# A change to a kernel

A Trainium2 kernel in raw Bass for eight cores. Each change is traced through the code before it is run; then its result is given, and at the end why.

## The inputs

From the reference program:

~~~python
D_MODEL = 2048
BATCH = 1
SEQ = 512
DEPTH = 1
D_RNN = 2048
RNN_BLOCKS = 16
RNN_BLOCK = D_RNN // RNN_BLOCKS
RNN_CONV = 4
LRU_C = 8.0
D_CONV = 2048
CONF_WIDTH = 31
MEM_LEN = 256
XA_HEADS = 4
XA_HEAD_DIM = D_MODEL // XA_HEADS
N_KEYS = 128
N_EXPERTS = N_KEYS * N_KEYS
PEER_HEADS = 8
PEER_KEY_DIM = 128
PEER_HALF = PEER_KEY_DIM // 2
PEER_TOPK = 16
PEER_HK = PEER_HEADS * PEER_TOPK
PEER_TOKEN_BLOCK = 128
DN_ALPHA = (2 * DEPTH) ** 0.25
DN_BETA = (8 * DEPTH) ** -0.25
LN_EPS = 1e-5
IN_WIDTH = 2 * D_RNN + 2 * D_CONV + 2 * D_MODEL
IN_SPLITS = (D_RNN, 2 * D_RNN, 2 * D_RNN + D_CONV, 2 * D_RNN + 2 * D_CONV, 2 * D_RNN + 2 * D_CONV + D_MODEL)
kernel_name = 'hybrid_rglru_conformer_peer_deepnorm'
~~~

The reference program's inputs, by name, type and shape, before any split over the cores:

~~~text
x: float32 [1, 512, 2048]
mem: float32 [1, 256, 2048]
w_in: float32 [1, 2048, 12288]
b_in: float32 [1, 12288]
rnn_conv_w: float32 [1, 4, 2048]
rnn_conv_b: float32 [1, 2048]
rnn_w_a: float32 [1, 16, 128, 128]
rnn_b_a: float32 [1, 2048]
rnn_w_x: float32 [1, 16, 128, 128]
rnn_b_x: float32 [1, 2048]
rnn_lambda: float32 [1, 2048]
w_rnn_out: float32 [1, 2048, 2048]
conf_dw_w: float32 [1, 31, 2048]
conf_dw_b: float32 [1, 2048]
conf_ln_g: float32 [1, 2048]
conf_ln_b: float32 [1, 2048]
w_conf_out: float32 [1, 2048, 2048]
b_conf_out: float32 [1, 2048]
w_mix_out: float32 [1, 2048, 2048]
ln1_g: float32 [1, 2048]
ln1_b: float32 [1, 2048]
xa_w_q: float32 [1, 2048, 2048]
xa_w_k: float32 [1, 2048, 2048]
xa_w_v: float32 [1, 2048, 2048]
xa_w_o: float32 [1, 2048, 2048]
ln2_g: float32 [1, 2048]
ln2_b: float32 [1, 2048]
peer_w_q: float32 [1, 2048, 1024]
peer_sub_keys: float32 [1, 2, 128, 64]
peer_u: float32 [1, 16384, 2048]
peer_v: float32 [1, 16384, 2048]
ln3_g: float32 [1, 2048]
ln3_b: float32 [1, 2048]
~~~

## The kernel

This version passes the check below. Parts that the changes do not touch are left out, as marked.

~~~python
from contextlib import ExitStack
import concourse.bass as bass
from concourse import mybir
F32 = mybir.dt.float32
F32R = mybir.dt.float32r
U32 = mybir.dt.uint32
ACT = mybir.ActivationFunctionType
ALU = mybir.AluOpType
AX_X = mybir.AxisListType.X
CORES = 8
P = 128
D = 2048
HALF = D // 2
SEQ = 512
OWN = SEQ // CORES
KC = D // P
HK = KC // 2
BANK = 512
M = 256
RNN_K, CONF_K = 4, 31
WIN = 96
HALO = WIN - OWN
HEADS, HD = 4, 512
HC = HD // P
PH, NK, TOPK, PKH = 8, 128, 16, 64
PHH = PH // 2
ALPHA = 2.0 ** 0.25
EPS = 1e-5
GELU_C = 0.7978845608028654
GELU_A = 0.044715
COLS = {}
# ... lines 32 to 36 left out
NCOLS = _n
IDENT, PAIRS, ONES, DIAG, STACK = range(5)
ROWS = ("b_cg", "b_ca", "b_grnn", "b_gconf", "b_out")
LN_ROWS = ("g1", "be1", "g2", "be2", "g3", "be3")
NLN = len(LN_ROWS)
RING, MORE = 7, 6
SLOTS_ALL = RING + MORE
PARTS = PHH
QUADS = OWN // PARTS
QUAD = P // PARTS
GATE_PAIR = 2
GATES = GATE_PAIR * 2 * P
ROOM = 3200
EARLY_DOTS = 8
TAPS = [(h, k) for h in range(2) for k in range(CONF_K)]
TAP_SLOTS = dict(zip(range(2, 11), (10, 7, 8, 4, 7, 7, 7, 7, 5)))
def at(c):
    start = (c % HK) * P + (c // HK) * OWN
    return slice(start, start + OWN)
class Count:
    def __init__(self, sem, known):
        self.sem, self.known, self.values = sem, known, {}
    def mark(self, name):
        assert name not in self.values, name
        self.values[name] = len(self.values) + 1
        return 1
    def at(self, name):
        return self.known[name] if self.known else 1
def mixer_order():
    names = ("cg0", "ca0"), ("cg1", "ca1"), ("gr", "grnn", "gconf", "rnn", "cfo")
    window0, window1, squares = ([(n, k) for n in part for k in range(KC if part is names[2] else HK)] for part in names)
    gr, grnn, gconf, rnn, cfo = (squares[i * KC:(i + 1) * KC] for i in range(5))
    early, late = rnn[:KC - 4], rnn[KC - 4:]
    slots = [window0[6:], gr[:3] + window1[:8], window1[8:], gr[3:9], gr[9:],
             grnn[:6], grnn[6:11], grnn[11:], gconf[:6], gconf[6:11], gconf[11:], early[:6], early[6:11],
             early[11:] + cfo[:5], cfo[5:11], cfo[11:]]
    return window0[:6], slots, late
FIRST, SLOTS, REST = mixer_order()
HEAD_ORDER = (0, 2, 1, 3)
HEAD_CHUNKS = [hd * HC + k for hd in HEAD_ORDER for k in range(HC)]
LATER = [(n, k) for n in ("mix", "q") for k in range(KC)] + [("k", c) for c in HEAD_CHUNKS]
LATER += [(n, k) for n in ("v", "xo", "pq") for k in range(HK if n == "pq" else KC)]
MORE_FROM = REST[0]
def load_order():
    order = FIRST[:2]
    for q, t in enumerate(FIRST[2:]):
        order += [("xw", q), t]
    order += [("xr", 0)]
    for c, tiles in enumerate(SLOTS):
        for i, t in enumerate(tiles):
            order.append(t)
            if i == 1 and c + 1 < KC:
                order.append(("xr", c + 1))
    return order + REST, LATER
def program(nc, dram, known):
    top = ExitStack()
    counts = {}
    with top:
        def sb(name, shape, dt=F32, ctx=top):
            return ctx.enter_context(nc.sbuf_tensor(name, shape, dt))
        def sem(name):
            return top.enter_context(nc.semaphore(name))
        def count(name):
            counts[name] = Count(sem(name), known.get(name) if known else None)
            return counts[name]
        psum = top.enter_context(nc.psum_tensor("psum", [P, 8, BANK], F32))
        def pair(p):
            return psum[:, 2 * p:2 * p + 2, :].rearrange("p b n -> p (b n)")
# ... lines 105 to 122 left out
        gw = sb("lru_gates", [P, GATES], ctx=actx)
        gw_hi, gw_lo = (sb(f"lru_gates_{n}", [P, 2 * P], F32R, actx) for n in ("hi", "lo"))
# ... lines 125 to 166 left out
        t1, t2, gfm = tm
        sp = [cst[:, k * KC:(k + 1) * KC] for k in range(8)]
        *cst_sum, conf_mean, conf_sd = (cstat[:, k * OWN:(k + 1) * OWN] for k in range(4))
        cwq, keys = cwin[:, 0:HALF], cwin[:, HALF:HALF + 2 * NK]
# ... lines 171 to 176 left out
        KEY_BANKS = (0, 1, 6, 0)
        def col(name, k=0):
            return vec[:, COLS[name] + k:COLS[name] + k + 1]
        def slots_of(name, k=0):
            v = vec[:, COLS[name] + k * KC:COLS[name] + (k + 1) * KC]
            return v.unsqueeze(2).to_broadcast([P, KC, OWN])
        def by_slot(v):
            return v.rearrange("p (s t) -> p s t", t=OWN)
        V, A, E, G = count("vector_done"), count("scalar_done"), count("tensor_done"), count("pool_done")
        tile_used = count("tile_used")
        loaded = [sem(f"ring_loaded{i}") for i in range(SLOTS_ALL)]
        vec_in, const_in, mask_in, ln_in, out_sent = (
            sem(n) for n in ("vec_in", "const_in", "mask_in", "norm_rows_in", "out_sent"))
        gw_in = sem("gates_in")
        x96_in = sem("x_window_in")
        xr_half = sem("lru_input_half")
        x_hi_made, x_lo_made = sem("x_hi_made"), sem("x_lo_made")
        w_hi_made, w_lo_made = sem("w_hi_made"), sem("w_lo_made")
        row_in = {n: sem(f"in_{n}") for n in ("b_cg0", "b_cg1", "b_ca0", "b_ca1") + ROWS[2:]}
# ... lines 196 to 199 left out
        before = {}
        turn = list(range(RING))
        for t in order_a + order_b:
# ... lines 203 to 206 left out
            place[t], before[t] = i, last.get(i)
            nth[t] = nth[last[i]] + 1 if i in last else 1
            last[i] = t
        def tile(t):
            return ring[place[t]]
        def in_ring(eng, t):
            eng.wait_ge(loaded[place[t]], 16 * nth[t])
        gathered = [sem(f"gathered{i}") for i in range(SLOTS_ALL)]
        def xown(k):
            return x96[:, (k + 1) * WIN - OWN:(k + 1) * WIN]
        def load_row(eng, name, dst):
            if name[:-1] in row_names:
                src = dram["rows"][ROWS.index(name[:-1])]
                k = int(name[-1])
                for n, start, w in ((OWN, 0, BANK), (HALO, BANK, M)):
                    for b in range(P // n):
                        part = src[k * HALF + b * w:k * HALF + (b + 1) * w]
                        eng.dma_start(dst[b * n:(b + 1) * n, start:start + w], part.unsqueeze(0).to_broadcast([n, w]))\
                           .then_inc(row_in[name], 16)
                return
            src = dram["rows"][ROWS.index(name)]
            for k in range(2):
                eng.dma_start(dst[k * OWN:(k + 1) * OWN, :],
                              src[k * HALF:(k + 1) * HALF].unsqueeze(0).to_broadcast([OWN, HALF]))\
                   .then_inc(row_in[name], 16)
        with nc.Block() as block:
            @block.sync
            def _(sp):
                def load(t):
                    old = before[t]
                    if old is None:
                        if place[t] >= RING:
                            sp.wait_ge(xr_half, 2 * KC)
                    elif old[0] == "xw":
                        sp.wait_ge(x_lo_made, old[1] + 1)
                    elif old[0] == "xr":
                        sp.wait_ge(w_lo_made, 2 * old[1] + 2)
                    else:
                        sp.wait_ge(tile_used.sem, tile_used.at(old))
                    n = dram[t[0]].shape[-1]
                    sp.dma_start(tile(t)[:, 0:n], dram[t[0]][t[1]]).then_inc(loaded[place[t]], 16)
                def load_gates(c):
                    if c:
                        sp.wait_ge(V.sem, V.at(f"gw_lo{c - 1}"))
                    sp.dma_start(gw[:, :], dram["gates_w"][c // GATE_PAIR]).then_inc(gw_in, 16)
                sp.dma_start(x96[:, :], dram["x96"]).then_inc(x96_in, 16)
                for t in order_a:
                    load(t)
                    if t == ("cg0", 1):
                        load_row(sp, "b_cg0", xres)
                        load_row(sp, "b_ca0", gfm)
                    if t == ("xr", 0):
                        sp.dma_start(vec[:, :], dram["vecs"]).then_inc(vec_in, 16)
                        sp.dma_start(mask[:, :], dram["mask"].to_broadcast([P, SEQ])).then_inc(mask_in, 16)
                        sp.dma_start(consts[:, :], dram["consts"]).then_inc(const_in, 16)
                        load_gates(0)
                    if t[0] == "xr" and t[1] and t[1] % GATE_PAIR == 0:
                        load_gates(t[1])
                    if t == ("rnn", KC - 1):
                        sp.wait_ge(xr_half, 2 * KC)
                        sp.dma_start(mem[:, :].rearrange("p (m n) -> p m n", m=2),
                                     dram["mem"].rearrange("(m p) n -> p m n", p=P)).then_inc(mem_in, 16)
                        sp.dma_start(ln_rows[:, :], dram["ln_rows"]).then_inc(ln_in, 16)
                        sp.dma_start(row_pick[:, :], dram["ln_row_pick"]).then_inc(ln_in, 16)
                for t in order_b:
                    load(t)
                    if t == ("pq", 0):
                        sp.dma_start(keys, dram["keys"]).then_inc(keys_in, 16)
                sp.wait_ge(A.sem, A.at("x2_hi"))
                sp.wait_ge(V.sem, V.at("x2_lo"))
                for part, src in enumerate((x2_hi, x2_lo)):
                    for k in range(2):
                        sp.dma_start(x_rows[part * OWN:(part + 1) * OWN, k * HALF:(k + 1) * HALF].bitcast(F32),
                                     src[k * OWN:(k + 1) * OWN, :].bitcast(F32)).then_inc(rows_moved, 16)
                for b in range(2):
                    sp.wait_ge(V.sem, V.at(f"ln3_x{b}"))
                    sp.dma_start(dram["out"][:, b * BANK:(b + 1) * BANK], xres[:, b * BANK:(b + 1) * BANK])\
                      .then_inc(out_sent, 16)
                sp.wait_ge(out_sent, 32)
            @block.gpsimd
            def _(pool):
# ... lines 288 to 296 left out
                for g in range(2 * OWN):
                    if g < OWN and g % QUADS == 0:
                        pool.wait_ge(V.sem, V.at(f"rows{g // QUADS}"))
                    if g < SLOTS_ALL:
                        pool.wait_ge(tile_used.sem, tile_used.at(last[g]))
                    else:
                        old = g - SLOTS_ALL
                        if old < OWN:
                            pool.wait_ge(V.sem, V.at(f"dot{old}_1"))
                        else:
                            pool.wait_ge(E.sem, E.at(f"down{old - OWN}"))
                    t = g % OWN
                    pool.indirect_dma_start(ring[g % SLOTS_ALL][:, :], None, dram["peer_u" if g < OWN else "peer_v"],
                                            bass.IndirectOffsetOnAxis(ap=rows[:, t:t + 1], axis=0))\
                        .then_inc(gathered[g % SLOTS_ALL], 16)
            @block.tensor
            def _(pe):
                def square_tile(p, lhs, t, first, last, w=HALF):
                    in_ring(pe, t)
                    for b in range(w // BANK):
                        for k in range(2):
                            lhs_k = lhs[b][k] if isinstance(lhs, list) else lhs
                            ins = pe.matmul(psum[k * OWN:(k + 1) * OWN, 2 * p + b, :], lhs_k,
                                            tile(t)[:, k * w + b * BANK:k * w + (b + 1) * BANK], start=first, stop=last)
                    ins.then_inc(tile_used.sem, tile_used.mark(t))
                def window_tile(t):
                    in_ring(pe, t)
                    for r in range(2):
                        k = 2 * t[1] + r
                        for b in range(2):
                            for g in range(OWN // HALO):
                                to, own = b * OWN + g * HALO, x96[:, k * WIN + (1 + g) * HALO:k * WIN + (2 + g) * HALO]
                                pe.matmul(win_own[t[0][:2]][to:to + HALO, :], own,
                                          tile(t)[:, r * HALF + b * BANK:r * HALF + (b + 1) * BANK],
                                          start=k == 0, stop=k == KC - 1, tile_position=(0, to))
                        for b in range(P // HALO):
                            ins = pe.matmul(win_halo[t[0][:2]][b * HALO:(b + 1) * HALO, :],
                                            x96[:, k * WIN:k * WIN + HALO],
                                            tile(t)[:, r * HALF + b * M:r * HALF + (b + 1) * M],
                                            start=k == 0, stop=k == KC - 1, tile_position=(0, b * HALO))
                    ins.then_inc(tile_used.sem, tile_used.mark(t))
                def transposes(name, src, p, halves_of=None):
                    for j in range(HK):
                        if halves_of and j % 4 == 0:
                            pe.wait_ge(V.sem, V.at(f"{halves_of}{j // 4}"))
                        ins = pe.transpose(psum[:, 2 * p + j // 4, (j % 4) * P:(j % 4 + 1) * P],
                                           src[:, j * P:(j + 1) * P], square[IDENT])
                    ins.then_inc(E.sem, E.mark(f"T_{name}"))
                def xr(c, s):
                    pe.wait_ge(x_lo_made, 2 * s + 2)
                    if c:
                        pe.wait_ge(V.sem, V.at(f"xp{c - 1}"))
                    pe.wait_ge(w_lo_made, 2 * c + s + 1)
                    for k in range(HK):
                        kk = s * HK + k
                        wh, wl = w_hi[s][:, k * P:(k + 1) * P], w_lo[s][:, k * P:(k + 1) * P]
                        xh, xl = x_hi[:, kk * SEQ:(kk + 1) * SEQ], x_lo[:, kk * SEQ:(kk + 1) * SEQ]
                        pe.matmul(xr_bank, wh, xh, start=kk == 0, stop=False)
                        pe.matmul(xr_bank, wh, xl, start=False, stop=False)
                        ins = pe.matmul(xr_bank, wl, xh, start=False, stop=kk == KC - 1)
                    ins.then_inc(xr_half, 1)
                def lru_gates(c):
                    pe.wait_ge(V.sem, V.at(f"gw_lo{c}"))
                    pe.wait_ge(V.sem, V.at(f"xc_lo{c}"))
                    if c:
                        pe.wait_ge(A.sem, A.at(f"thi{c - 1}"))
                    for j in range(2):
                        wh, wl = gw_hi[:, j * P:(j + 1) * P], gw_lo[:, j * P:(j + 1) * P]
                        pe.matmul(psum[:, 2 + j, :], wh, xc_hi[:, :], start=True, stop=False)
                        pe.matmul(psum[:, 2 + j, :], wh, xc_lo[:, :], start=False, stop=False)
                        ins = pe.matmul(psum[:, 2 + j, :], wl, xc_hi[:, :], start=False, stop=True)
                    ins.then_inc(E.sem, E.mark(f"gates{c}"))
                def window_transposes(k):
                    pe.wait_ge(V.sem, V.at(f"c{k}"))
                    for to, start, matrix in ((win_own["cg"], 0, IDENT), (win_halo["cg"], BANK, DIAG)):
                        for j in range(to.shape[-1] // P):
                            ins = pe.matmul(to[:, j * P:(j + 1) * P], t2[:, start + j * P:start + (j + 1) * P],
                                            square[matrix], start=True, stop=True)
                    ins.then_inc(E.sem, E.mark(f"T_c{k}"))
                def conf_stat(i):
                    pe.wait_ge(V.sem, V.at(f"conf_sum{i}"))
                    pe.matmul(psum[:, 4 + i, 0:OWN], square[ONES], cst_sum[i], start=True, stop=True)\
                      .then_inc(E.sem, E.mark(f"conf_stat{i}"))
                def lru_out(k):
                    pe.wait_ge(V.sem, V.at("gconf"))
                    pe.wait_ge(V.sem, V.at("r_first" if k < HK else f"own{k}"))
                    square_tile(3, hown[:, at(k)], ("rnn", k), k == 0, k == KC - 1)
                pe.wait_ge(x96_in, 16)
                for t in FIRST:
                    window_tile(t)
                for c in range(KC):
                    xr(c, 0)
                    xr(c, 1)
                    if c == 3:
                        window_transposes(1)
                    if c == 5:
                        pe.wait_ge(A.sem, A.at("gr_tm"))
                        pe.wait_ge(V.sem, V.at("gr_tm"))
                        transposes("gr", xres, 3)
                    if c == 12:
                        conf_stat(1)
                    for i, t in enumerate(SLOTS[c]):
                        if i == (len(SLOTS[c]) + 1) // 2:
                            lru_gates(c)
                            if c == 11:
                                conf_stat(0)
                        n, k = t
                        if n in ("cg0", "ca0", "ca1"):
                            window_tile(t)
                        elif n == "cg1":
                            if k == 0:
                                pe.wait_ge(const_in, 16)
                                window_transposes(0)
                                pe.wait_ge(A.sem, A.at("cwin0_1"))
                            window_tile(t)
                        elif n == "cfo":
                            pe.wait_ge(V.sem, V.at("conf_out"))
                            square_tile(2, r1[0][:, at(k)], t, k == 0, k == KC - 1)
                        elif n == "rnn":
                            lru_out(k)
                        else:
                            if n != "gr":
                                taken = "gr_bias" if n == "grnn" else "grnn"
                                pe.wait_ge(V.sem, V.at(taken))
                            square_tile(3, xown(k), t, k == 0, k == KC - 1)
                for t in REST:
                    lru_out(t[1])
                pe.wait_ge(V.sem, V.at("merged"))
                transposes("merged", t1, 2)
                pe.wait_ge(A.sem, A.at("merged_fm"))
                pe.wait_ge(V.sem, V.at("merged_fm"))
                def norm_row(n, i, p):
                    pe.wait_ge(ln_in, 32)
                    row = 2 * (n - 1) + i
                    for b in range(2):
                        ins = pe.matmul(psum[:, 2 * (p + i) + b, :], row_pick[:, row * P:(row + 1) * P],
                                        ln_rows[:, b * BANK:(b + 1) * BANK], start=True, stop=True)
                    ins.then_inc(E.sem, E.mark(f"ln{n}_row{i}"))
                def norm(n, bank, p=None):
                    for i, ready in enumerate((V, A)):
                        if p is not None:
                            norm_row(n, i, p)
                        pe.wait_ge(ready.sem, ready.at(f"ln{n}_sum{i}"))
                        pe.matmul(psum[:, bank, i:i + 1], square[PAIRS], stat[:, i:i + 1], start=True, stop=True)\
                          .then_inc(E.sem, E.mark(f"ln{n}_stat{i}"))
                for k in range(KC):
                    square_tile(3, t2[:, at(k)], ("mix", k), k == 0, k == KC - 1)
                    if k in (5, 7, 9, 11):
                        i = (k - 5) // 2
                        if i >= 2:
                            done = V if i % 2 else A
                            pe.wait_ge(done.sem, done.at(f"mem_t{i - 2}"))
                        pe.wait_ge(mem_in, 16)
# ... lines 450 to 468 left out
                def key_tiles(j):
                    for k in range(HC):
                        c = HEAD_CHUNKS[j * HC + k]
                        square_tile(1 + j % 2, cwq[:, at(c)], ("k", c), k == 0, k == HC - 1)
                def key_transposes(j):
                    pe.wait_ge(A.sem, A.at(f"qk{j}_tm"))
                    pe.wait_ge(V.sem, V.at(f"qk{j}_tm"))
                    if j:
                        pe.wait_ge(A.sem, A.at(f"qk{j - 1}_fm"))
                        pe.wait_ge(V.sem, V.at(f"qk{j - 1}_fm"))
                    transposes(f"qk{j}", qk_tm[j % 2], 0)
                def scores(g):
                    pe.wait_ge(A.sem, A.at(f"qk{2 * g + 1}_fm"))
                    pe.wait_ge(V.sem, V.at(f"qk{2 * g + 1}_fm"))
                    for c in range(KC):
                        for k in range(2):
                            ins = pe.matmul(psum[k * OWN:(k + 1) * OWN, 6 + g, 0:M],
                                            qk_t[2 * g + k][:, at(c)], mem_t[:, c * M:(c + 1) * M],
                                            start=c == 0, stop=c == KC - 1)
                    ins.then_inc(E.sem, E.mark(f"scores{g}"))
                def prob_transposes(g):
                    pe.wait_ge(V.sem, V.at(f"soft{g}"))
                    for m in range(2):
                        ins = pe.transpose(psum[:, 6 + g, m * P:(m + 1) * P],
                                           probs[:, g * M + m * P:g * M + (m + 1) * P], square[IDENT])
                    ins.then_inc(E.sem, E.mark(f"T_p{g}"))
                def p_mem(g):
                    pe.wait_ge(A.sem, A.at(f"p_t{g}"))
                    for i, taken in enumerate((A, V)):
                        if g:
                            pe.wait_ge(taken.sem, taken.at(f"pm{g - 1}_{i}"))
                        for j in range(HK):
                            c = i * HK + j
                            for m in range(2):
                                ins = pe.matmul(pair(1 + i)[:, j * P:(j + 1) * P], mem[:, m * D + c * P:m * D + (c + 1) * P],
                                                p_t[:, g * M + m * P:g * M + (m + 1) * P], start=m == 0, stop=m == 1)
                        ins.then_inc(E.sem, E.mark(f"pm{g}_{i}"))
# ... lines 506 to 549 left out
                def query_tiles(j):
                    for r in range(2):
                        t = ("pq", 2 * j + r)
                        in_ring(pe, t)
                        for q in range(HK):
                            c = HK * r + q
                            for k in range(2):
                                ins = pe.matmul(psum[k * OWN:(k + 1) * OWN, 3 if j else 2, j * P:(j + 1) * P], t2[:, at(c)],
                                                tile(t)[:, q * M + k * P:q * M + (k + 1) * P],
                                                start=c == 0, stop=c == KC - 1)
                        ins.then_inc(tile_used.sem, tile_used.mark(t))
                def query_transposes(parts, taken, name):
                    pe.wait_ge(taken.sem, taken.at(f"pq_tm_{name}"))
                    for j in parts:
                        ins = pe.transpose(psum[:, 5 if j else 4, j * P:(j + 1) * P], t1[:, j * P:(j + 1) * P],
                                           square[IDENT])
                    ins.then_inc(E.sem, E.mark(f"T_pq_{name}"))
                def key_scores(parts, taken, name):
                    pe.wait_ge(keys_in, 16)
                    pe.wait_ge(taken.sem, taken.at(f"pq_fm_{name}"))
                    for j in parts:
                        for k in range(2):
                            ins = pe.matmul(psum[k * OWN:(k + 1) * OWN, KEY_BANKS[j], 0:2 * NK],
                                            pq_fm[:, j * P + k * OWN:j * P + (k + 1) * OWN], keys, start=True, stop=True)
                        ins.then_inc(E.sem, E.mark(f"key_scores{j}"))
                def by_expert(g, wide, name, bank):
                    pe.wait_ge(V.sem, V.at(f"{name}{g}"))
                    for q in range(PARTS):
                        ins = pe.matmul(psum[q * QUAD:(q + 1) * QUAD, bank, g * QUADS:(g + 1) * QUADS], wide[g][:, :],
                                        square[STACK][:, q:OWN:PARTS], start=True, stop=True, tile_position=(0, q * QUAD))
                    ins.then_inc(E.sem, E.mark(f"T_{name}{g}"))
# ... lines 581 to 629 left out
            def _(act):
                def w_his(c, s):
                    in_ring(act, ("xr", c))
                    if c:
                        act.wait_ge(xr_half, 2 * c + s - 1)
                    act.activation(w_hi[s][:, :], tile(("xr", c))[:, s * HALF:(s + 1) * HALF], ACT.Copy)\
                       .then_inc(w_hi_made, 1)
                def window_tanh(k):
                    act.wait_ge(V.sem, V.at(f"cg{k}"))
                    act.activation(t1[:, 0:BANK + M], t1[:, 0:BANK + M], ACT.Tanh, scale=0.5)\
                       .then_inc(A.sem, A.mark(f"th_c{k}"))
                def window_in(k):
                    act.wait_ge(E.sem, E.at(f"T_c{k}"))
                    for i, (n, src, w) in enumerate(((OWN, win_own["cg"], BANK), (HALO, win_halo["cg"], M))):
                        to = HALO if n == OWN else 0
                        win = cwin[:, :].rearrange("p (b j h t) -> p b j h t", b=P // n, h=2, t=WIN)
                        act.activation(win[:, :, :, k, to:to + n],
                                       src.rearrange("p (j b t) -> p b j t", b=P // n, t=n),
                                       ACT.Copy, scale=0.5).then_inc(A.sem, A.mark(f"cwin{k}_{i}"))
                def gates_hi(c):
                    act.wait_ge(gw_in, 16 * (c // GATE_PAIR + 1))
                    if c:
                        act.wait_ge(E.sem, E.at(f"gates{c - 1}"))
                    start = c % GATE_PAIR * 2 * P
                    act.activation(gw_hi[:, :], gw[:, start:start + 2 * P], ACT.Copy).then_inc(A.sem, A.mark(f"gw_hi{c}"))
                def lru_first(c):
                    act.wait_ge(V.sem, V.at(f"xp{c}"))
                    if c:
                        act.wait_ge(V.sem, V.at(f"ix{c - 1}"))
                    act.activation(xc[:, :], xp[:, 0:SEQ], ACT.Identity, scale=col("rnn_w", c),
                                   bias=col("rnn_b", c)).then_inc(A.sem, A.mark(f"conv{c}_0"))
                    act.wait_ge(V.sem, V.at(f"conv{c}_3"))
                    act.activation(xc_hi[:, :], xc[:, :], ACT.Copy).then_inc(A.sem, A.mark(f"xc_hi{c}"))
                def lru_second(c):
                    act.wait_ge(E.sem, E.at(f"gates{c}"))
                    if c:
                        act.wait_ge(V.sem, V.at(f"own{c - 1}"))
                    act.activation(la[:, :], psum[:, 2, :], ACT.Tanh, bias=half_b[:, c:c + 1], scale=0.5)\
                       .then_inc(A.sem, A.mark(f"thr{c}"))
                    act.activation(ix[:, :], psum[:, 3, :], ACT.Tanh, bias=half_b[:, KC + c:KC + c + 1], scale=0.5)\
                       .then_inc(A.sem, A.mark(f"thi{c}"))
                    act.wait_ge(V.sem, V.at(f"la{c}"))
                    act.activation(tv[:, :], la[:, :], ACT.Tanh, scale=decay[:, c:c + 1])\
                       .then_inc(A.sem, A.mark(f"tanh{c}"))
                    act.activation(sq[:, :], la[:, :], ACT.Exp, scale=decay[:, KC + c:KC + c + 1])\
                       .then_inc(A.sem, A.mark(f"a2{c}"))
                    act.activation(av[:, :], la[:, :], ACT.Exp, scale=decay[:, c:c + 1])\
                       .then_inc(A.sem, A.mark(f"a{c}"))
                    act.wait_ge(V.sem, V.at(f"m2{c}"))
                    act.activation(sq[:, :], sq[:, :], ACT.Sqrt, scale=-1.0).then_inc(A.sem, A.mark(f"root{c}"))
                def first_bank(name, dst, p, scale=1.0):
                    act.activation(dst[:, 0:BANK], psum[:, 2 * p, :], ACT.Copy, scale=scale)\
                       .then_inc(A.sem, A.mark(name))
                for q in range(4):
                    in_ring(act, ("xw", q))
                    act.activation(x_hi[:, q * D:(q + 1) * D], tile(("xw", q))[:, :], ACT.Copy).then_inc(x_hi_made, 1)
                for s in range(2):
                    w_his(0, s)
                act.wait_ge(V.sem, V.at("sp_abs"))
                act.activation(sp[0], sp[1], ACT.Exp, scale=-1.0).then_inc(A.sem, A.mark("sp_exp"))
                act.wait_ge(V.sem, V.at("sp_w"))
                act.activation(sp[3], sp[2], ACT.Ln).then_inc(A.sem, A.mark("sp_ln"))
                act.wait_ge(vec_in, 16)
                for c in range(KC):
                    gates_hi(c)
                    if c in (1, 3):
                        window_tanh(c // 2)
                    if c == 5:
                        act.wait_ge(tile_used.sem, tile_used.at(("gr", KC - 1)))
                        first_bank("gr_tm", xres, 3)
                    if c == 6:
                        act.wait_ge(V.sem, V.at("gelu"))
                        load_row(act, "b_grnn", xres)
                    if c == 11:
                        act.wait_ge(V.sem, V.at(f"conv_add1_{CONF_K - 1}"))
                        load_row(act, "b_out", cwq)
                    lru_first(c)
# ... lines 707 to 722 left out
                    if c == 11:
                        act.wait_ge(V.sem, V.at("gconf"))
                        act.dma_start(xres[:, :], dram["x_own"]).then_inc(res_in, 16)
                        act.activation(t2[:, :], t2[:, :], ACT.Tanh, scale=0.5).then_inc(A.sem, A.mark("th_conf"))
                    if c == 12:
                        act.wait_ge(E.sem, E.at("conf_stat1"))
                        act.activation(conf_sd, psum[:, 5, 0:OWN], ACT.Sqrt, bias=eps[:, :])\
                           .then_inc(A.sem, A.mark("conf_sd"))
                        act.wait_ge(V.sem, V.at("conf_affine"))
                        act.activation(r1[1][:, :], r1[0][:, :], ACT.Tanh, scale=0.5)\
                           .then_inc(A.sem, A.mark("conf_tanh"))
                    lru_second(c)
                    if c == 11:
                        act.wait_ge(V.sem, V.at("conf_center"))
                        act.activation(r1[1][:, :], r1[0][:, :], ACT.Square).then_inc(A.sem, A.mark("conf_sq"))
                act.wait_ge(E.sem, E.at("T_merged"))
                first_bank("merged_fm", t2, 2, scale=0.5)
                def norm(name, bank, z, scratch):
                    act.wait_ge(V.sem, V.at(f"{name}_mean"))
                    act.activation(scratch, z, ACT.Square, bias=stat[:, 2:3], accum_out=stat[:, 1:2])\
                       .then_inc(A.sem, A.mark(f"{name}_sum1"))
                    act.wait_ge(E.sem, E.at(f"{name}_stat1"))
                    act.activation(stat[:, 3:4], psum[:, bank, 1:2], ACT.Sqrt, bias=eps[:, :])\
                       .then_inc(A.sem, A.mark(f"{name}_sd"))
                for i in (0, 2):
# ... lines 748 to 758 left out
                def keys_out(j):
                    act.wait_ge(tile_used.sem, tile_used.at(("k", HEAD_CHUNKS[j * HC + HC - 1])))
                    if j >= 2:
                        act.wait_ge(E.sem, E.at(f"T_qk{j - 2}"))
                    first_bank(f"qk{j}_tm", qk_tm[j % 2], 1 + j % 2)
                def keys_in(g):
                    for j in (2 * g, 2 * g + 1):
                        act.wait_ge(E.sem, E.at(f"T_qk{j}"))
                        first_bank(f"qk{j}_fm", qk_t[j], 0)
                def soft_exp(g):
                    act.wait_ge(V.sem, V.at(f"soft_max{g}"))
                    act.activation(probs[:, g * M:(g + 1) * M], psum[:, 6 + g, 0:M], ACT.Exp,
                                   bias=soft[:, 2 + g:3 + g], scale=HD ** -0.5, accum_out=soft[:, 4 + g:5 + g])\
                       .then_inc(A.sem, A.mark(f"soft_exp{g}"))
                def probs_in(g):
                    act.wait_ge(E.sem, E.at(f"T_p{g}"))
                    act.activation(p_t[:, g * M:(g + 1) * M], psum[:, 6 + g, 0:M], ACT.Copy)\
                       .then_inc(A.sem, A.mark(f"p_t{g}"))
                def p_mem_in(g):
                    act.wait_ge(E.sem, E.at(f"pm{g}_0"))
                    act.activation(pm_t[:, g * D:g * D + HALF], pair(1), ACT.Copy).then_inc(A.sem, A.mark(f"pm{g}_0"))
# ... lines 780 to 791 left out
                p_mem_in(1)
                act.wait_ge(tile_used.sem, tile_used.at(("v", HK - 1)))
                first_bank("o_tm", t1, 0)
                act.wait_ge(E.sem, E.at("T_o0"))
# ... lines 796 to 801 left out
                act.activation(pick[:, :].rearrange("p (t m) -> p t m", m=QUAD),
                               square[STACK][:, 0:OWN].unsqueeze(2).to_broadcast([P, OWN, QUAD]), ACT.Copy)\
                   .then_inc(A.sem, A.mark("pick"))
                act.wait_ge(tile_used.sem, tile_used.at(("pq", HK - 1)))
                act.activation(t1[:, P:BANK], psum[:, 3, P:], ACT.Copy).then_inc(A.sem, A.mark("pq_tm_others"))
                act.wait_ge(E.sem, E.at("T_pq_others"))
# ... lines 808 to 820 left out
            def _(dve):
                def own(ins, name):
                    ins.then_inc(V.sem, V.mark(name))
                    dve.wait_ge(V.sem, V.at(name))
                def w_los(c, s):
                    dve.wait_ge(w_hi_made, 2 * c + s + 1)
                    dve.tensor_tensor(w_lo[s][:, :], tile(("xr", c))[:, s * HALF:(s + 1) * HALF],
                                      w_hi[s][:, :].bitcast(F32), ALU.subtract).then_inc(w_lo_made, 1)
                def window_gate(k):
                    for n in ("b_cg", "b_ca"):
                        dve.wait_ge(row_in[f"{n}{k}"], 16 * (P // OWN + P // HALO))
                    if k:
                        dve.wait_ge(E.sem, E.at("T_c0"))
                    dve.wait_ge(tile_used.sem, tile_used.at((f"ca{k}", HK - 1)))
                    for n, to, row in (("cg", t1, xres), ("ca", t2, gfm)):
                        dve.tensor_tensor(to[:, 0:BANK], win_own[n], row[:, 0:BANK], ALU.add)\
# ... lines 837 to 843 left out
                def lru_first(c):
                    dve.wait_ge(xr_half, 2 * c + 2)
                    if c:
                        dve.wait_ge(V.sem, V.at(f"conv{c - 1}_3"))
                    else:
                        dve.wait_ge(G.sem, G.at("pad"))
                    dve.scalar_tensor_tensor(xp[:, RNN_K - 1:], xr_bank, col("b_xr", c), mask[:, :],
                                             ALU.add, ALU.mult).then_inc(V.sem, V.mark(f"xp{c}"))
                def lru_conv(c):
# ... lines 853 to 862 left out
                    dve.tensor_tensor(gw_lo[:, :], gw[:, start:start + 2 * P], gw_hi[:, :].bitcast(F32), ALU.subtract)\
                       .then_inc(V.sem, V.mark(f"gw_lo{c}"))
                    dve.wait_ge(A.sem, A.at(f"xc_hi{c}"))
                    dve.tensor_tensor(xc_lo[:, :], xc[:, :], xc_hi[:, :].bitcast(F32), ALU.subtract)\
                       .then_inc(V.sem, V.mark(f"xc_lo{c}"))
                win = cwin[:, :].rearrange("p (s t) -> p s t", t=WIN)
                def by_half(v, h):
                    return v.rearrange("p (j h t) -> p j h t", h=2, t=OWN)[:, :, h, :]
                def weights_of(name, h, k=0):
                    v = vec[:, COLS[name] + k * KC:COLS[name] + (k + 1) * KC]
                    return v.rearrange("p (j h) -> p j h", h=2)[:, :, h].unsqueeze(2).to_broadcast([P, HK, OWN])
                def tap(h, k):
                    if k == 0:
                        dve.wait_ge(A.sem, A.at(f"cwin{h}_1"))
                    src = win[:, :, k + 2:k + 2 + OWN].rearrange("p (j h) t -> p j h t", h=2)[:, :, h, :]
                    acc, product = by_half(r1[0][:, :], h), by_half((r1[1] if k else r1[0])[:, :], h)
                    own(dve.tensor_tensor(product, src, weights_of("conf_w", h, k), ALU.mult), f"tap{h}_{k}")
                    own(dve.tensor_tensor(acc, acc, product if k else weights_of("conf_b", h), ALU.add),
                        f"conv_add{h}_{k}")
                def lru_second(c, taps):
                    dve.wait_ge(A.sem, A.at(f"thr{c}"))
                    dve.scalar_tensor_tensor(la[:, :], la[:, :], 1.0, mask[:, :], ALU.add, ALU.mult)\
                       .then_inc(V.sem, V.mark(f"la{c}"))
                    dve.wait_ge(A.sem, A.at(f"thi{c}"))
                    dve.scalar_tensor_tensor(ix[:, :], ix[:, :], 1.0, xc[:, :], ALU.add, ALU.mult)\
                       .then_inc(V.sem, V.mark(f"ix{c}"))
                    for t in taps[:1]:
                        tap(*t)
                    dve.wait_ge(A.sem, A.at(f"a2{c}"))
                    dve.scalar_tensor_tensor(sq[:, :], sq[:, :], 1.0, tv[:, :], ALU.add, ALU.mult)\
                       .then_inc(V.sem, V.mark(f"m2{c}"))
                    for t in taps[1:]:
                        tap(*t)
                    dve.wait_ge(A.sem, A.at(f"root{c}"))
                    own(dve.scalar_tensor_tensor(ix[:, :], ix[:, :], 0.5, sq[:, :], ALU.mult, ALU.mult), f"u{c}")
                    own(dve.tensor_tensor_scan(la[:, :], av[:, :], ix[:, :], 0.0, ALU.mult, ALU.add), f"h{c}")
                    if c < HK:
                        dve.tensor_copy(hown[:, at(c)], la[:, SEQ - OWN:]).then_inc(V.sem, V.mark(f"own{c}"))
                    else:
                        dve.scalar_tensor_tensor(hown[:, at(c)], la[:, SEQ - OWN:], 0.5, gfm[:, at(c)], ALU.mult, ALU.mult)\
                           .then_inc(V.sem, V.mark(f"own{c}"))
                def spread_t(v):
                    return v.unsqueeze(1).to_broadcast([P, KC, OWN])
                def second_bank(name, dst, p, scale=None):
                    if scale is None:
                        ins = dve.tensor_copy(dst[:, BANK:2 * BANK], psum[:, 2 * p + 1, :])
                    else:
                        ins = dve.tensor_scalar(dst[:, BANK:2 * BANK], psum[:, 2 * p + 1, :], scale, None, ALU.mult)
                    ins.then_inc(V.sem, V.mark(name))
                for q in range(4):
                    dve.wait_ge(x_hi_made, q + 1)
                    dve.tensor_tensor(x_lo[:, q * D:(q + 1) * D], tile(("xw", q))[:, :],
                                      x_hi[:, q * D:(q + 1) * D].bitcast(F32), ALU.subtract).then_inc(x_lo_made, 1)
                for s in range(2):
                    w_los(0, s)
# ... lines 918 to 939 left out
                for c in range(KC):
# ... lines 941 to 985 left out
                    if c == HK - 1:
                        done, gelu = (v[:, :].rearrange("p (j h t) -> p j h t", h=2, t=OWN)[:, :, 0, :]
                                      for v in (hown, gfm))
                        dve.wait_ge(V.sem, V.at(f"own{HK - 1}"))
                        dve.scalar_tensor_tensor(done, done, 0.5, gelu, ALU.mult, ALU.mult)\
                           .then_inc(V.sem, V.mark("r_first"))
# ... lines 992 to 1028 left out
                def residual(name, p):
                    dve.scalar_tensor_tensor(xres[:, :], xres[:, :], ALPHA, pair(p), ALU.mult, ALU.add,
                                             accum_out=stat[:, 0:1]).then_inc(V.sem, V.mark(f"{name}_sum0"))
# ... lines 1032 to 1044 left out
                def keys_out(j):
                    dve.wait_ge(tile_used.sem, tile_used.at(("k", HEAD_CHUNKS[j * HC + HC - 1])))
                    if j >= 2:
                        dve.wait_ge(E.sem, E.at(f"T_qk{j - 2}"))
                    second_bank(f"qk{j}_tm", qk_tm[j % 2], 1 + j % 2)
                def keys_in(g):
                    for j in (2 * g, 2 * g + 1):
                        dve.wait_ge(E.sem, E.at(f"T_qk{j}"))
                        second_bank(f"qk{j}_fm", qk_t[j], 0)
                def softmax(g):
                    dve.wait_ge(E.sem, E.at(f"scores{g}"))
                    own(dve.tensor_reduce(soft[:, g:g + 1], psum[:, 6 + g, 0:M], AX_X, ALU.max), f"soft_m{g}")
                    dve.tensor_scalar(soft[:, 2 + g:3 + g], soft[:, g:g + 1], -HD ** -0.5, None, ALU.mult)\
                       .then_inc(V.sem, V.mark(f"soft_max{g}"))
                    dve.wait_ge(A.sem, A.at(f"soft_exp{g}"))
                    own(dve.reciprocal(soft[:, 6 + g:7 + g], soft[:, 4 + g:5 + g]), f"soft_r{g}")
                    dve.tensor_scalar(probs[:, g * M:(g + 1) * M], probs[:, g * M:(g + 1) * M], soft[:, 6 + g:7 + g],
                                      None, ALU.mult).then_inc(V.sem, V.mark(f"soft{g}"))
                def p_mem_in(g):
                    dve.wait_ge(E.sem, E.at(f"pm{g}_1"))
                    dve.tensor_copy(pm_t[:, g * D + HALF:(g + 1) * D], pair(2)).then_inc(V.sem, V.mark(f"pm{g}_1"))
# ... lines 1066 to 1093 left out
                def top16(name, searches):
                    for k in range(2):
                        for what in ("max", "index", "drop"):
                            if k and what == "drop":
                                continue
                            for n, (first, rest, s_out, i_out) in enumerate(searches):
# ... lines 1100 to 1107 left out
                                ins.then_inc(V.sem, V.mark(f"{name}_{what}{k}_{n}"))
                            dve.wait_ge(V.sem, V.at(f"{name}_{what}{k}_{len(searches) - 1}"))
                def pick_experts(g):
                    dve.wait_ge(E.sem, E.at(f"key_scores{g}"))
# ... lines 1112 to 1139 left out
                    for k in range(2):
                        half = slice(k * OWN, (k + 1) * OWN)
                        dve.scalar_tensor_tensor(wide_e[g][half, k * TOPK:(k + 1) * TOPK], keys_of[g][half, 0:TOPK],
                                                 float(NK), keys_of[g][half, TOPK:], ALU.mult, ALU.add)\
                           .then_inc(V.sem, V.mark(f"experts{g}" if k else f"experts_first{g}"))
                    dve.tensor_scalar(total[:, 3 * g:3 * g + 1], best[g][:, 0:1], -1.0, None, ALU.mult)\
                       .then_inc(V.sem, V.mark(f"largest{g}"))
                    dve.wait_ge(E.sem, E.at(f"T_experts{g}"))
                    part = slice(g * QUADS, (g + 1) * QUADS)
                    dve.tensor_copy(rows[:, part], psum[:, 0, part]).then_inc(V.sem, V.mark(f"rows{g}"))
                def expert_gates(g):
                    inverse = total[:, 3 * g + 2:3 * g + 3]
                    dve.wait_ge(A.sem, A.at(f"gate_exp{g}"))
                    own(dve.reciprocal(inverse, total[:, 3 * g + 1:3 * g + 2]), f"gate_r{g}")
                    dve.wait_ge(G.sem, G.at(f"wide_g{g}"))
                    for k in range(2):
                        half = slice(k * OWN, (k + 1) * OWN)
                        dve.tensor_scalar(wide_g[g][half, k * TOPK:(k + 1) * TOPK], gate_e[g][half, :], inverse[half, :], 0.5,
                                          ALU.mult, ALU.mult)\
                           .then_inc(V.sem, V.mark(f"gates{g}" if k else f"gates_first{g}"))
                for g in range(PARTS - 1):
                    pick_experts(g)
                for t in range(OWN):
# ... lines 1163 to 1178 left out
                    if t % QUADS == QUADS - 1:
# ... lines 1180 to 1190 left out
                        for k in range(PARTS):
                            start, step = i * QUADS * OWN + k, OWN + PARTS
                            part = slice(k * QUAD, (k + 1) * QUAD)
                            dve.scalar_tensor_tensor(spread[part, start:start + (QUADS - 1) * step + 1:step], q[part, :], 1.0,
                                                     d[part, :], ALU.add, ALU.mult)\
                               .then_inc(V.sem, V.mark(f"acts{i}" if k == PARTS - 1 else f"acts{i}_{k}"))
                dve.wait_ge(E.sem, E.at(f"down{OWN - 1}"))
                residual("ln3", 0)
                norm("ln3", 2, 2)
    return {n: c.values for n, c in counts.items()}
def kernel(**inputs):
# ... lines 1202 to 1205 left out
    def natural(w):
        return np.ascontiguousarray(w).reshape(-1, P, D)
    def halves(w):
        return np.ascontiguousarray(w.reshape(-1, 2, P, HALF).transpose(0, 2, 1, 3)).reshape(-1, P, D)
    def by_group(w):
        return np.ascontiguousarray(w.reshape(HK, 2, P, 2, 2, BANK).transpose(4, 0, 2, 1, 3, 5)).reshape(-1, P, D)
    def by_heads(w):
        return np.ascontiguousarray(w.reshape(2, HK, P, 2, 4, P).transpose(4, 0, 2, 1, 3, 5)).reshape(-1, P, D)
    def features(v):
        return np.ascontiguousarray(v.reshape(v.shape[0], -1, P).transpose(2, 1, 0))
    def by_chunk(v):
        return v.reshape(-1, P).T
    def by_slot(v):
        return v.reshape(-1, 2, HK, P).transpose(3, 0, 2, 1).reshape(P, -1)
# ... lines 1220 to 1250 left out
    for n in range(CORES):
# ... lines 1252 to 1254 left out
        np.fill_diagonal(diag, np.tile(real[-WIN:-OWN], P // HALO))
# ... lines 1256 to 1264 left out
    def build(known):
        nc = bacc.Bacc("TRN2", target_bir_lowering=False, num_devices=CORES)
        dram = {n: nc.dram_tensor(f"d_{n}", v.shape, F32, kind="ExternalInput").ap() for n, v in maps[0].items()}
        dram["out"] = nc.dram_tensor("out", (P, HALF), F32, kind="ExternalOutput").ap()
        return nc, program(nc, dram, known)
# ... lines 1270 to 1275 left out
~~~

## The check

Each version is built for the chip and then run in the instruction-level simulator with its race detector on. The run must end, and the outputs must be finite and agree with the reference within bounds. A version can fail by a data race, a semaphore race, a deadlock, NaN or inf, wrong values, a read of memory that it has not written, or a refusal by the build. The simulator fills memory that was never written with NaN and refuses most reads of bytes that still belong to an earlier tile.

## Change 1, to the kernel above

~~~diff
--- before.py
+++ after.py
@@ -342,19 +342,21 @@
                         ins = pe.transpose(psum[:, 2 * p + j // 4, (j % 4) * P:(j % 4 + 1) * P],
                                            src[:, j * P:(j + 1) * P], square[IDENT])
                     ins.then_inc(E.sem, E.mark(f"T_{name}"))
-                def xr(c, s):
-                    pe.wait_ge(x_lo_made, 2 * s + 2)
+                def xr(c, part):
+                    s, k0 = part // 2, part % 2 * HK // 2
+                    pe.wait_ge(x_lo_made, part + 1)
                     if c:
                         pe.wait_ge(V.sem, V.at(f"xp{c - 1}"))
                     pe.wait_ge(w_lo_made, 2 * c + s + 1)
-                    for k in range(HK):
+                    for k in range(k0, k0 + HK // 2):
                         kk = s * HK + k
                         wh, wl = w_hi[s][:, k * P:(k + 1) * P], w_lo[s][:, k * P:(k + 1) * P]
                         xh, xl = x_hi[:, kk * SEQ:(kk + 1) * SEQ], x_lo[:, kk * SEQ:(kk + 1) * SEQ]
                         pe.matmul(xr_bank, wh, xh, start=kk == 0, stop=False)
                         pe.matmul(xr_bank, wh, xl, start=False, stop=False)
                         ins = pe.matmul(xr_bank, wl, xh, start=False, stop=kk == KC - 1)
-                    ins.then_inc(xr_half, 1)
+                    if part % 2:
+                        ins.then_inc(xr_half, 1)
                 def lru_gates(c):
                     pe.wait_ge(V.sem, V.at(f"gw_lo{c}"))
                     pe.wait_ge(V.sem, V.at(f"xc_lo{c}"))
@@ -385,18 +387,22 @@
                 for t in FIRST:
                     window_tile(t)
                 for c in range(KC):
-                    xr(c, 0)
-                    xr(c, 1)
-                    if c == 3:
-                        window_transposes(1)
+                    between = 0 if c in (0, 5) else 3
+                    for part in range(4 - between):
+                        xr(c, part)
                     if c == 5:
                         pe.wait_ge(A.sem, A.at("gr_tm"))
                         pe.wait_ge(V.sem, V.at("gr_tm"))
                         transposes("gr", xres, 3)
-                    if c == 12:
-                        conf_stat(1)
                     for i, t in enumerate(SLOTS[c]):
-                        if i == (len(SLOTS[c]) + 1) // 2:
+                        if between and 1 <= i <= between:
+                            xr(c, i)
+                        if i == between:
+                            if c == 3:
+                                window_transposes(1)
+                            if c == 12:
+                                conf_stat(1)
+                        if i == between + 3:
                             lru_gates(c)
                             if c == 11:
                                 conf_stat(0)
@@ -419,6 +425,10 @@
                                 taken = "gr_bias" if n == "grnn" else "grnn"
                                 pe.wait_ge(V.sem, V.at(taken))
                             square_tile(3, xown(k), t, k == 0, k == KC - 1)
+                    if len(SLOTS[c]) <= between + 3:
+                        lru_gates(c)
+                        if c == 11:
+                            conf_stat(0)
                 for t in REST:
                     lru_out(t[1])
                 pe.wait_ge(V.sem, V.at("merged"))
~~~

### Trace

1. The hunks, in order.
 - `xr(c, s)` becomes `xr(c, part)`: four quarter calls over `xr_bank`, `w_hi`, `w_lo`, `x_hi`, `x_lo`. The `x_lo_made` threshold changes, and `xr_half` is incremented only at odd parts.
 - The PE loop gains `between`, which is 0 for c = 0 and 5, and 3 otherwise. Parts 1 to 3 move between square or window tiles. `window_transposes(1)` and `conf_stat(1)` move to `i == between`, and `lru_gates(c)` to `i == between + 3`.
 - A tail after the tile loop issues `lru_gates(c)`, with `conf_stat(0)` at c = 11, for short slots.

2. Quarter indices. `part % 2 * HK // 2` is (part % 2 · 8) // 2, so 0 or 4. Part 0 gives s = 0, k 0..3, kk 0..3. Part 1 gives kk 4..7, part 2 gives s = 1, k 0..3, kk 8..11, and part 3 gives kk 12..15. All sixteen are covered once. `start=kk == 0` falls only in part 0 and `stop` in part 3.

3. Is `x_lo_made >= part + 1` enough? Vector writes `x_lo[:, q * D:(q + 1) * D]`, which is 2048 columns or four chunks of 512, and then increments. Part reads chunks 4·part..4·part+3, which is exactly q = part. `x_hi` of that q is read by the same Vector instruction, so it is finished too.

4. Counts of `xr_half`. Part 1 raises it to 2c+1 and part 3 to 2c+2. `w_his(c, s)` waits for 2c+s-1: for c = 1, s = 0 this is 1, met when part 1 of c = 0 ends, the last reader of `w_hi[0]`. For s = 1 it is 2, met after part 3. Vector's `lru_first` waits for 2c+2 = 2, the complete sum. The final total is 32 = `2 * KC`. The increments sit on matmuls, and matmuls complete in program order by the Trainium skill's TensorE page, so the last one covers the quarters before it.

5. Are the gates issued exactly once? The slot lengths are 10, 11, 8, 6, 7, 6, 5, 5, 6, 5, 5, 6, 5, 6, 6, 5.
 - c = 0, between 0: gates at i = 3 (formerly 5), and 10 <= 3 is false.
 - c = 5, length 6: i = 3 as before, with no tail.
 - c = 1 and 2: at i = 6. c = 4, length 7: at i = 6. No tail, since 11, 8 and 7 exceed 6.
 - The rest have length 5 or 6: i never reaches 6 and the tail fires.
 Every slot has more than three tiles, so parts 1, 2 and 3 all run. `conf_stat(0)` follows the gates of c = 11 once, and `conf_stat(1)` comes at i = 3 of c = 12.

6. Can an open accumulation in `xr_bank` be disturbed by tiles between its quarters? By the Trainium skill's PSUM page, a first matmul clears bits over its whole bank. `xr_bank` takes SEQ = 512 fp32 outputs, a full bank. Gates use banks 2 and 3, `square_tile(3, ...)` uses 6 and 7, cfo uses 4 and 5, and `conf_stat` uses 4 or 5. The definitions of `xr_bank`, `win_own` and `win_halo` are left out. In c = 0 the passing code already keeps window accumulations open from FIRST across a whole xr sum, which begins with a start, so sharing a bank would already have cleared bits there. The interleaving adds no new kind of clear for window tiles: k = 0 of cg1 comes at i = 3 of c = 1, after part 3, and ca1 k = 0 starts in c = 2.
 That last case needs its own look: ca1 0 now starts while the xr sum of c = 2 is open. A clear would reach `xr_bank` only on a shared bank, and a 512-wide fp32 output leaves no room for sharing.

7. Ring and loads. The order of `tile_used.mark(t)` is unchanged. Could a tile before a quarter wait for a ring slot that this same sum must release? With seven slots, the slot of ("xr", 3) goes to ("gr", 3), which waits for `w_lo_made` 8. That needs xr of c = 2 finished, not c = 3. The slot of ("xr", 7) goes to ("grnn", 13), i = 2 of slot 7: it needs 16, which part 2 of c = 7 has already required. ("xr", 6) yields to ("xr", 7) at 14, likewise required. The rotation itself is partly left out; plain rotation was used here. ("xr", c) is loaded in slot c-1, so it is not behind any tile of slot c.

8. Do tiles now ahead of the gates wait on results of those gates? gr tiles wait only for the ring. rnn 0..7 wait for `r_first`, made at c = 7. rnn 8..10 in slot 12 wait for own8..own10, and rnn 11 in slot 13 waits for own11. All come from earlier c. `conf_stat(1)` stays ahead of the gates of c = 12, the same order as on ACT: its wait on `conf_stat1` precedes `lru_second(12)`.

9. Tiles now ahead of a quarter are the sharper question: Vector's `lru_first(c)` waits for 2c+2, so a tile at i = 0..2 must not wait on Vector work placed after it.
 - c = 1: gr 0..2 have no such wait. `window_transposes(0)` and `cwin0_1` come at i = 3, after part 3.
 - c = 3: `window_transposes(1)` also comes at i = 3, after part 3.
 - c = 5: grnn 0 waits for `gr_bias`, which needs the gr transposes. With between = 0 all quarters precede both, so this cycle is shut out.
 - c = 6 and 7: the `gr_bias` wait is already met.
 - c = 8: gconf 0 waits for `grnn`. The last grnn tile is in slot 7, so its input is ready before xr of c = 8. Vector's place for it is left out.
 - c = 11: rnn 0 waits for `gconf`, input ready after slot 10. ACT waits for it after its `lru_first(11)`, which does not place Vector's instruction. Left out.
 - c = 13: cfo 0 at i = 1 waits for `conf_out`. It uses `conf_tanh` of c = 12, ahead of ACT's `lru_second(12)`. Vector's place is left out.
 If any of these three came after Vector's `lru_first` of the same c, PE and Vector would wait on each other. No printed line puts one there.

10. Reuse of `xr_bank`: each part of c waits for `xp{c-1}`, so Vector's read precedes the overwrite. Gates of c still wait for `thi{c-1}` before writing banks 2 and 3. `conf_stat(1)` writes bank 5 before cfo starts in slot 13. Operands are unchanged in kind.

11. Weighing. Indices, counts, banks and semaphore thresholds close. The riskiest new access is the wait of early tiles inside an open xr sum. For c = 5 it is closed by `between = 0 if c in (0, 5) else 3`. For c = 8, 11 and 13 the inputs are ready a slot earlier, but Vector's order is not printed, which leaves a deadlock as the main residual risk. The forecast is a pass.

Verdict before the run: it passes the check (chance of passing: 72 in 100).

### Result

The version deadlocked.

~~~text
DeadlockException: Deadlock detected!
simulate(): machine quiescent with 21 timeline(s) still parked — deadlock:
  Core 0: DVE waits for PE, PE waits for SP, SP waits for DVE.
  Core 0: DVE is stuck at I-5458 (EventSemaphore, just before kernel.py:860): lru_input_half (Sem125) is 3 and must be >= 4. PE I-1477 (Matmult, kernel.py:357) would add 1, but comes 16 instructions after I-1459, where PE is stuck; 28 more instructions would add to it.
  Core 0: PE is stuck at I-1459 (Matmult, kernel.py:319): ring_loaded4 (Sem109) is 48 and must be >= 64. SP I-115 (DMACopy, kernel.py:247) would add 16, but comes 1 instruction after I-113, where SP is stuck; 21 more instructions would add to it.
  Core 0: SP is stuck at I-113 (DMACopy, kernel.py:251): vector_done (Sem100) is 31 and must be >= 36. DVE I-5459 (TensorScalarPtr, kernel.py:860) would add 1, but comes 1 instruction after I-5458, where DVE is stuck; 664 more instructions would add to it.
  Core 0: PL is stuck at I-537 (EventSemaphore, just before kernel.py:292): vector_done (Sem100) is 31 and must be >= 393. DVE I-5459 (TensorScalarPtr, kernel.py:860) would add 1, but comes 1 instruction after I-5458, where DVE is stuck; 664 more
~~~

## Trying a fix

At c = 1, `lru_input_half` is 3: two from c = 0, one from part 1. Vector's `lru_first(1)` needs 4, from part 3. PE has issued part 2 and waits in `square_tile` for ("gr", 2), the fourth load of `ring_loaded4` (48 of 64). SP queues that load behind `load_gates(2)`, which waits for `gw_lo1` (36 against 31), made after `lru_first(1)`. Pool's line is cut, but merely follows. `between` = 3 sets this off at every odd c below 15 except 5. Part 3 must precede tile 2 there; moving it leaves load order and ring rotation alone. Tile 0 or 1 also waits for `grnn`, `gconf` or `conf_out` at c = 8, 11, 13; Vector's places are left out, but likely follow `lru_first(c)`, so all quarters go first there.

~~~diff
--- before.py
+++ after.py
@@ -388,5 +388,5 @@
                     window_tile(t)
                 for c in range(KC):
-                    between = 0 if c in (0, 5) else 3
+                    between = 0 if c in (0, 5, 8, 11, 13) else 3 - c % 2
                     for part in range(4 - between):
                         xr(c, part)
@@ -397,5 +397,5 @@
                     for i, t in enumerate(SLOTS[c]):
                         if between and 1 <= i <= between:
-                            xr(c, i)
+                            xr(c, 3 - between + i)
                         if i == between:
                             if c == 3:
~~~

At c = 1, 3, 7, 9 and 15, parts 0 and 1 precede tile 0, part 2 tile 1 and part 3 tile 2, so the sum needs no load behind `load_gates`. Slots 8, 11 and 13 regain their old order. Each part and gate is still issued once: gates fall at i = 5 for c = 1 and 3, in the tail for 7, 9 and 15. The remaining risk is left-out Vector waits or bank definitions in the interleaved slots; a pass is likely. Chance of passing: 88 in 100.

The patched version passed the check.

The pass confirms that the loop at c = 1 is gone, and no other shows; nothing was run on a chip. The patch cures it but over-orders. "likely follow `lru_first(c)`" guesses at left-out lines: 8, 11 and 13 were never tested alone and give up all interleaving. c = 15 has no later gate load, yet loses a tile's overlap. "Part 3 must precede tile 2" holds only while `load_gates` keeps its place on SP; a later place there is another mend, not run.

## Why change 1 failed

The deciding rule is in the code: waits on in-order queues must not form a loop. A tile ahead of part 3 depends on everything ahead of its load on SP. For tile 2 of an odd slot below 15 that includes `load_gates(c + 1)`, which depends on the finished sum through `gw_lo{c}`. In the passing kernel `xr(c, 0)` and `xr(c, 1)` preceded every tile of the slot, so that wait could be met. A chip would hang too: the Trainium skill's page on hangs names an unsatisfiable set of semaphore waits as a cause.

The trace in hindsight. Step 9 failed: "c = 1: gr 0..2 have no such wait." It looked only for direct waits on Vector and skipped the first line of `square_tile`, `in_ring(pe, t)`. Step 7 did visit the loads, but tested only the slot waits inside `load(t)`. It never reached `if t[0] == "xr" and t[1] and t[1] % GATE_PAIR == 0: load_gates(t[1])`, which `load_order` puts between the tiles with i = 1 and i = 2 of an odd slot below 15.

The same loop was open at c = 3, 7, 9, 11 and 13; step 9 passed over it there too.

Step 11 then said that the semaphore thresholds close, and named c = 8, 11 and 13 as the residual risk because of Vector's order. No run showed a loop through `grnn`, `gconf` or `conf_out`. The patched version puts all quarters first in those slots, so its pass does not tell whether they needed it. The index, slot-length and `xr_half` counts recount correctly.

To carry over. When tiles are moved ahead of the matmuls that finish a sum, follow each tile's load back through the whole in-order load queue, other transfers' waits included, and check that none needs a result of the unfinished sum.
